# A change to a kernel

A Trainium2 kernel in raw Bass for eight cores. Each change is traced through the code before it is run; then its result is given, and at the end why.

## The inputs

From the reference program:

~~~python
D_MODEL = 1024
BATCH = 32
SEQ = 256
DEPTH = 4
DEC_BATCH = 4
DEC_SEQ = 1024
PAST_LEN = 256
GRID_W = 64
N_HEADS = 16
HEAD_DIM = D_MODEL // N_HEADS
WIN_ROWS_MAX = 8
WIN_COLS = 16
Q_COL_BLOCK = WIN_COLS
K_COL_BLOCK = 2 * WIN_COLS
CONV_WIDTH = 31
D_FF = 4 * D_MODEL
N_MIXERS = 2
N_ATTN = (DEPTH + 1) // 2
N_CONV = DEPTH // 2
RMS_EPS = 1e-6
LN_EPS = 1e-5
kernel_name = "hybrid_natten_conformer_flow_step"
def setup_inputs(seed: int = 0) -> dict:
    key = jax.random.key(seed)
    ks = jax.random.split(key, 21)
    d = D_MODEL
    def nrm(k, shape, s):
        return jax.random.normal(k, shape, jnp.float32) * s
    return {
        "x_prompt": nrm(ks[0], (BATCH, SEQ, d), 1.0),
        "x_sample": nrm(ks[1], (DEC_BATCH, DEC_SEQ, d), 1.0),
        "cache_k": nrm(ks[2], (DEC_BATCH, N_ATTN, PAST_LEN, N_HEADS, HEAD_DIM), 1.0),
        "cache_v": nrm(ks[3], (DEC_BATCH, N_ATTN, PAST_LEN, N_HEADS, HEAD_DIM), 1.0),
        "c": nrm(ks[4], (DEC_BATCH, d), 1.0),
        "c_ctx": nrm(ks[5], (d,), 1.0),
        "norm_g": 1.0 + nrm(ks[6], (DEPTH, 2, d), 0.02),
        "w_ada": nrm(ks[7], (DEPTH, d, 6 * d), 0.5 * d ** -0.5),
        "b_ada": nrm(ks[8], (DEPTH, 6 * d), 0.01),
        "w_qkv": nrm(ks[9], (N_ATTN, d, 3 * d), d ** -0.5),
        "w_o": nrm(ks[10], (N_ATTN, d, d), d ** -0.5),
        "rpb": nrm(ks[11], (N_ATTN, N_HEADS, 2 * WIN_ROWS_MAX - 1, 2 * WIN_COLS - 1), 0.1),
        "w_pw1": nrm(ks[12], (N_CONV, d, 2 * d), d ** -0.5),
        "w_dw": nrm(ks[13], (N_CONV, CONV_WIDTH, d), CONV_WIDTH ** -0.5),
        "b_dw": nrm(ks[14], (N_CONV, d), 0.01),
        "conv_ln_g": 1.0 + nrm(ks[15], (N_CONV, d), 0.02),
        "conv_ln_b": nrm(ks[16], (N_CONV, d), 0.01),
        "w_pw2": nrm(ks[17], (N_CONV, d, d), d ** -0.5),
        "w_up": nrm(ks[18], (DEPTH, d, D_FF), d ** -0.5),
        "w_down": nrm(ks[19], (DEPTH, D_FF, d), D_FF ** -0.5),
        "final_g": 1.0 + nrm(ks[20], (d,), 0.02),
    }
~~~

## The kernel

This version passes the check below. Parts that the changes do not touch are left out, as marked.

~~~python
import numpy as np
import concourse.bass as bass
import concourse.mybir as mybir
from concourse.bass_utils import run_bass_kernel_spmd
F32 = mybir.dt.float32
F32R = mybir.dt.float32r
BF16 = mybir.dt.bfloat16
U8 = mybir.dt.uint8
AF = mybir.ActivationFunctionType
ALU = mybir.AluOpType
D = 1024
TOK = 1536
NT = 3
DEPTH = 4
# ... lines 15 to 33 left out
        for hf in range(2):
# ... lines 35 to 39 left out
NPIECE = len(piece_plan())
PLAN = []
def tile_kf(w, f0, nf):
    return np.ascontiguousarray(
        w[:, f0:f0 + nf].reshape(8, 128, nf).transpose(1, 0, 2)).reshape(128, 8 * nf)
def build_wall(inp):
    wall = np.empty((NPIECE, 128, 4096), np.float32)
    for n, (kind, l, j) in enumerate(PLAN):
        i = l // 2
# ... lines 49 to 55 stand in the diff
            wall[n] = tile_kf(inp["w_o"][i], j * 512, 512)
        elif kind == "pw1":
            w = inp["w_pw1"][i]
            cols = np.concatenate([np.arange(256 * j, 256 * j + 256),
                                   1024 + np.arange(256 * j, 256 * j + 256)])
            wall[n] = tile_kf(w[:, cols], 0, 512)
        elif kind == "pw2":
            wall[n] = tile_kf(inp["w_pw2"][i], j * 512, 512)
        elif kind == "up":
            wall[n] = tile_kf(inp["w_up"][l], j * 512, 512)
        elif kind == "down":
            hf, jj = divmod(j, 4)
# ... lines 68 to 83 left out
def chunk_rows(c):
    out = []
    for rq in range(16):
        rs = row_start(rq)
        if rs <= 2 * c + 1 and rs + 7 >= 2 * c:
            out.append(rq)
    return out
# ... lines 91 to 172 left out
    def __init__(self, name, init=None):
# ... lines 174 to 176 left out
    def events(self):
        ev = dict(self.r)
        if self.w is not None:
            s, v = self.w
            if ev.get(s, 0) < v:
                ev[s] = v
        return ev
class Eng:
# ... lines 185 to 187 left out
        self.items = []
        self.waited = {}
    def need(self, sem, val):
        if self.waited.get(sem, 0) >= val:
            return
        self.waited[sem] = val
        self.items.append(("wait", sem, val))
class Prog:
# ... lines 196 to 199 left out
    def new_sem(self, name):
        s = Sem(None, name)
        self.sems.append(s)
        return s
    def add_engine(self, name):
        self.eng[name] = Eng(name, self.new_sem("e_" + name))
    def _deps(self, eng, reads, writes, extra):
        for r in reads:
            if r.w is not None:
                s, v = r.w
                if s is eng.sem and eng.name == "pe":
                    continue
                eng.need(s, v)
        for w in writes:
            if w.w is not None:
                s, v = w.w
                if not (s is eng.sem and eng.name == "pe"):
                    eng.need(s, v)
            for s, v in w.r.items():
                if s is eng.sem and eng.name == "pe":
                    continue
                eng.need(s, v)
        for s, v in extra:
            if s is eng.sem:
                continue
            eng.need(s, v)
    def op(self, ename, fn, reads=(), writes=(), extra=()):
# ... lines 227 to 230 left out
        eng.items.append(("op", fn, eng.sem, 1))
# ... lines 232 to 238 left out
    def dma(self, qname, fn, sem, reads=(), writes=(), extra=()):
# ... lines 240 to 243 left out
        eng.items.append(("op", fn, sem, 16))
        for r in reads:
            if r.r.get(sem, 0) < ev[1]:
# ... lines 247 to 251 left out
    def emit(self):
        nc = self.nc
        from contextlib import ExitStack
        with ExitStack() as st:
            for s in self.sems:
                s.h = st.enter_context(nc.semaphore(s.name))
            block = st.enter_context(nc.Block())
            def runner(eng):
                def body(e):
                    for it in eng.items:
                        if it[0] == "wait":
                            e.wait_ge(it[1].h, it[2])
                        else:
                            ins = it[1](e)
                            ins.then_inc(it[2].h, it[3])
# ... lines 267 to 277 left out
        self.live = []
        self.inherit = {}
        self.off = 0
        self.n = 0
    def reset(self):
        for r in self.live:
            for s, v in r.events().items():
                if self.inherit.get(s, 0) < v:
                    self.inherit[s] = v
        self.live = []
        self.off = 0
    def view(self, off, nbytes, dtype):
        return self.t[:, off:off + nbytes].bitcast(dtype)
    def alloc(self, nbytes, dtype, name=None):
        nbytes = (nbytes + 31) // 32 * 32
        assert self.off + nbytes <= self.nbytes, (self.name, name, self.off, nbytes, self.nbytes)
        ap = self.t[:, self.off:self.off + nbytes].bitcast(dtype)
        self.last_off = self.off
        self.off += nbytes
        self.n += 1
        r = Res(f"{self.name}_{name}_{self.n}", init=self.inherit)
        self.live.append(r)
        return ap, r
def build_program():
    nc = bass.Bass("TRN2", target_bir_lowering=False)
    xT_d = nc.dram_tensor("xT", [D, TOK], F32, kind="ExternalInput").ap()
    wall_d = nc.dram_tensor("wall", [NPIECE, 128, 4096], F32, kind="ExternalInput").ap()
    vec_d = nc.dram_tensor("vecs", [128, NV], F32, kind="ExternalInput").ap()
    rpb_h = nc.dram_tensor("rpbp", [2, 7696], F32, kind="ExternalInput")
    ckT_d = nc.dram_tensor("ckT", [2, D, 256], F32, kind="ExternalInput").ap()
    cv_d = nc.dram_tensor("cv", [2, 256, D], F32, kind="ExternalInput").ap()
# ... lines 309 to 312 left out
    kT_d = nc.dram_tensor("kTo", [2, D, TOK], F32, kind="ExternalOutput").ap()
    vo_d = nc.dram_tensor("vo", [2, TOK, D], F32, kind="ExternalOutput").ap()
    P = Prog(nc)
# ... lines 316 to 319 left out
    hT = nc.alloc_sbuf_tensor("hTs", [128, 8, TOK], BF16)
    hT_r = [[Res(f"h{t}_{c}") for c in range(8)] for t in range(NT)]
    vecs = nc.alloc_sbuf_tensor("vecs_s", [128, NV], F32)
    vecs_r = Res("vecs")
    mods = [nc.alloc_sbuf_tensor(f"mod{n}", [128, 48, 2], F32) for n in range(2)]
    mods_r = [[Res(f"mod{n}_{j}") for j in range(12)] for n in range(2)]
    coefs = [nc.alloc_sbuf_tensor(f"coef{n}", [128, 2, 8, 2], F32) for n in range(2)]
    coefs_r = [[Res(f"coef{n}_{k}") for k in range(2)] for n in range(2)]
    cur = {"mod": mods[0], "mod_r": mods_r[0], "coef": coefs[0], "coef_r": coefs_r[0]}
    scond = nc.alloc_sbuf_tensor("scond", [128, 8, 2], BF16)
    scond_r = Res("scond")
    cst = nc.alloc_sbuf_tensor("cst_s", [128, 32], BF16)
    bmask = cst[:, 0:32]
    wr = nc.alloc_sbuf_tensor("wr", [128, 1152], BF16)
# ... lines 334 to 339 stand in the diff
    NSLOT = 3
    ring = [nc.alloc_sbuf_tensor(f"ring{i}", [128, 4096], BF16) for i in range(NSLOT)]
    ring_r = [Res(f"ring{i}") for i in range(NSLOT)]
    ring_sem = [P.new_sem(f"ringsem{i}") for i in range(NSLOT)]
    big = Region(nc, "big", 77824)
    scr = Region(nc, "scr", 28928)
    ps = [nc.alloc_psum_tensor(f"ps{i}", [128, 512], F32) for i in range(8)]
    ps_r = [Res(f"ps{i}") for i in range(8)]
    def V(name, n=1, j=0):
        o = VOFF[name] + j
        return vecs[:, o:o + n]
    st = {"next_load": 0, "next_use": 0, "psi": 0}
    def load_piece():
# ... lines 353 to 357 left out
        P.dma("pool", lambda e, n=n, s=s: e.dma_start(out=ring[s][:, :], in_=wall_d[n],
                                                      max_dma_last_dim=8192),
              ring_sem[s], writes=[ring_r[s]])
    def use_piece(kind, l, j):
        n = st["next_use"]
        PLAN.append((kind, l, j))
        st["next_use"] += 1
        return n % NSLOT
    def done_piece():
        load_piece()
    for _ in range(NSLOT):
        load_piece()
    held = set()
    def next_ps(lo=0, hi=8):
        for _ in range(9):
            i = st["psi"]
            if i < lo or i >= hi:
                i = lo
            st["psi"] = i + 1
            if i not in held:
                return i
        assert False
    sem_v = P.new_sem("ld_vecs")
    P.dma("sp", lambda e: e.dma_start(out=vecs[:, :], in_=vec_d), sem_v, writes=[vecs_r])
    sem_x = [P.new_sem(f"ld_x{t}") for t in range(NT)]
    for t in range(NT):
        P.dma("sp", lambda e, t=t: e.dma_start(
            out=xT[:, :, t * 512:(t + 1) * 512],
            in_=xT_d.rearrange("(c p) t -> p c t", p=128)[:, :, t * 512:(t + 1) * 512]),
            sem_x[t], writes=[xT_r[c][t] for c in range(8)],
            extra=[[], [(ring_sem[1], 16)], [(ring_sem[1], 32)]][t])
# ... lines 389 to 394 stand in the diff
    sem_cst = P.new_sem("ld_cst")
    P.dma("pool", lambda e: e.dma_start(out=cst[:, :], in_=cs_d), sem_cst, writes=[cst_r])
    sem_wr = P.new_sem("ld_wr")
    def load_wr(i):
        P.dma("pool", lambda e: e.dma_start(out=wr[:, :], in_=ct_d[i]), sem_wr, writes=[wr_r])
    load_wr(0)
    out_sems = []
    ada = {}
    ada_q = []
    def adaln_begin(l):
        ada_q.extend((l, j) for j in range(12))
    def adaln_piece():
# ... lines 407 to 409 left out
        pi = next_ps(0, 4) if st.get("in_attn") else next_ps()
        s = use_piece("ada", l, j)
        def fn(e):
            ins = None
            for fc in range(4):
                col = fc * 2
                for kc in range(8):
                    ins = e.matmul(ps[pi][:, col:col + 2],
                                   lhsT=ring[s][:, kc * 512 + fc * 128:kc * 512 + fc * 128 + 128],
                                   rhs=scond[:, kc, :], start=(kc == 0), stop=(kc == 7))
            return ins
# ... lines 421 to 443 left out
    def tick(rate=1):
        for it in pend:
            it[0] -= 1
        while pend and pend[0][0] <= 0:
            pend.pop(0)[1]()
        for _ in range(rate):
            if bq:
                bq.pop(0)[1]()
# ... lines 452 to 458 left out
    def ensure_h(t):
        while any(it[1] == t for it in ntiles):
            if any(it[0] == t for it in bq):
                bq.pop(0)[1]()
            else:
                pend.pop(0)[1]()
    ntiles = []
    def norm_begin(kind, l=None, k=None, banks=(5, 6, 7)):
        flush_deferred()
        scr.reset()
        ctx = {"kind": kind, "l": l, "k": k, "n": 0, "m": 0, "q": 0, "cnt": [0] * NT}
# ... lines 470 to 472 left out
        if kind == "final":
            ctx["stg"] = [scr.alloc(2048, F32, f"stg{i}") for i in range(4)]
            ctx["stg_sem"] = [P.new_sem(f"fin_st{i}") for i in range(4)]
            out_sems.extend(ctx["stg_sem"])
# ... lines 477 to 479 left out
        ntiles.extend((id(ctx), t) for t in range(NT))
# ... lines 481 to 483 left out
    def norm_chunk(ctx, c, t, lag=3):
        bk = ctx["bk"][t]
        sq, sq_r = ctx["sq"][ctx["q"] % 6]
# ... lines 487 to 522 left out
    def norm_out(ctx, c, t):
        tsl = slice(t * 512, (t + 1) * 512)
        ta, ta_r = ctx["last"]
        if ctx["kind"] == "final":
            q = ctx["m"] % 4
            ctx["m"] += 1
            sg, sg_r = ctx["stg"][q]
            ssem = ctx["stg_sem"][q]
# ... lines 531 to 533 left out
            P.dma("sp", lambda e: e.dma_start(
                out=yT_d[c * 128:(c + 1) * 128, tsl], in_=sg[:, :]), ssem, reads=[sg_r])
        else:
            k, s_ = ctx["k"], slot_of(t)
            sh0 = 0 if k == 0 else 24
            cf, md = ctx["coef"], ctx["mod"]
            P.op("act", lambda e: e.activation(
                out=hT[:, c, tsl], in_=ta[:, :], func=AF.Identity,
                scale=cf[:, k, c, s_:s_ + 1], bias=md[:, sh0 + c, s_:s_ + 1]),
                reads=[ta_r, ctx["coef_r"][k], ctx["mod_r"][(sh0 + c) // 4]], writes=[hT_r[t][c]])
# ... lines 544 to 556 stand in the diff
                    pi = next_ps()
                    def fn(e, s=s, fc=fc, t=t, pi=pi):
                        ins = None
                        w = ring[s][:, :].rearrange("p (k f) -> p k f", k=nk)
                        fw = 4096 // nk // fc_per_piece
                        for kc in range(nk):
                            ins = e.matmul(ps[pi][:, :], lhsT=w[:, kc, fc * fw:(fc + 1) * fw],
                                           rhs=src[:, kc, t * 512:(t + 1) * 512],
                                           start=(kc == 0), stop=(kc == nk - 1))
                        return ins
# ... lines 567 to 572 left out
    def linear_fm_t(kind, l, npieces, src, src_r, evac):
        slots = [use_piece(kind, l, j) for j in range(npieces)]
        for t in range(NT):
            for j in range(npieces):
                s = slots[j]
                for fc in range(4):
                    pi = next_ps()
                    def fn(e, s=s, fc=fc, t=t, pi=pi):
                        ins = None
                        for kc in range(8):
                            ins = e.matmul(ps[pi][:, :],
                                           lhsT=ring[s][:, kc * 512 + fc * 128:kc * 512 + fc * 128 + 128],
                                           rhs=src[:, kc, t * 512:(t + 1) * 512],
                                           start=(kc == 0), stop=(kc == 7))
                        return ins
# ... lines 588 to 592 left out
    def resid_evac(gate_chunk0, nctx=None, lag=3):
        def evac(j, fc, t, pi, per_piece=4):
# ... lines 595 to 605 left out
    def mlp(l):
        big.reset()
        hid, _ = big.alloc(16 * TOK * 2, BF16, "hid")
# ... lines 609 to 613 left out
        cnt = {"n": 0}
        hook = adaln_piece
        if l + 1 < DEPTH:
            adaln_begin(l + 1)
        for hf in range(2):
# ... lines 619 to 628 left out
            nctx = None
            if hf == 1:
                nctx = norm_begin("mod", l + 1, 0) if l + 1 < DEPTH else norm_begin("final")
            g2 = resid_evac(40, nctx, 2)
            def down_evac(j, fc, t, pi):
                g2(j, fc, t, pi, per_piece=2)
            linear_fm("down", l, 4, 16, hid, hid_r, down_evac, fc_per_piece=2, j0=hf * 4, hook=hook,
                      rate=3)
    def final_norm():
        flush_deferred()
# ... lines 639 to 748 stand in the diff
                        ins = e.matmul(ps[pi][:, :], lhsT=hT[:, kc, b * 128:(b + 1) * 128],
                                       rhs=ring[s][:, kc * 512:(kc + 1) * 512],
# ... lines 751 to 835 stand in the diff
                rs_ = row_start(rq)
# ... lines 837 to 900 stand in the diff
                    ins = b.mm_s(e)
                for b in blks:
                    if b.mm_g is not None:
                        ins = b.mm_g(e)
                return ins
            reads = []
            for b in blks:
# ... lines 908 to 945 stand in the diff
                _, o_i, s_i, blks = ent
# ... lines 947 to 1001 stand in the diff
        big.reset()
        vv, _ = big.alloc(NG * NTAU * 4, F32, "v")
        vv = vv.rearrange("p (c f t) -> p c f t", c=8, f=4)
        v_r = [[Res(f"v{c}_{f}", init=big.inherit) for f in range(4)] for c in range(8)]
        for c in range(8):
            big.live.extend(v_r[c])
        tail_off = big.off
        uS = []
# ... lines 1010 to 1017 left out
        sg = [big.alloc(2048, F32, f"sig{n}") for n in range(2)]
# ... lines 1019 to 1023 left out
        for n in range(2):
# ... lines 1025 to 1027 left out
            up2.append((ap.rearrange("p (g w) -> p g w", g=8), parts, P.new_sem(f"cvs{l}_{n}")))
# ... lines 1029 to 1036 left out
        cnt = {"n": 0}
# ... lines 1038 to 1088 left out
        SMB, SQB = 6, 7
# ... lines 1090 to 1092 left out
                def fn(e, src=src, bk=bk):
                    ins = None
                    for t in range(NT):
                        ins = e.matmul(ps[bk][32 * t:32 * t + 32, :],
                                       lhsT=ones_b[:, 0:32], rhs=src[:, :, t * 128:(t + 1) * 128],
                                       start=(ch == 0), stop=(ch == 7), skip_group_check=True)
                    return ins
# ... lines 1100 to 1143 left out
                    def fn(e, s=s, fc=fc, t=t, pi=pi):
                        ins = None
                        for kc in range(8):
                            ins = e.matmul(ps[pi][:, :],
                                           lhsT=ring[s][:, kc * 512 + fc * 128:kc * 512 + fc * 128 + 128],
                                           rhs=hT[:, kc, t * 512:(t + 1) * 512],
                                           start=(kc == 0), stop=(kc == 7))
                        return ins
# ... lines 1152 to 1165 left out
        for _ in range(4):
# ... lines 1167 to 1256 left out
            def fn(e):
                ins = None
                for kc in range(k0, k1):
                    ins = e.matmul(ps[pi][:, :],
                                   lhsT=ring[s][:, kc * 512 + fc * 128:kc * 512 + fc * 128 + 128],
                                   rhs=hT[:, kc, t * 512:(t + 1) * 512],
                                   start=(kc == 0), stop=(kc == 7))
                return ins
            P.op("pe", fn, reads=[ring_r[s]] + hT_r[t] + hc_r[t][k0:k1], writes=[ps_r[pi]])
        nctx = norm_begin("mod", l, 1, banks=(3, SMB, SQB))
# ... lines 1267 to 1286 left out
        for kc in range(8):
            for fch in range(4):
                pw2_mm(0, fch, fch, kc, kc + 1)
        for fch in range(4):
            gate(fch, 0, fch)
        for fch in range(4):
# ... lines 1293 to 1316 left out
    def late_x():
        norm_whole(2)
# ... lines 1319 to 1333 left out
    sp = P.eng["sp"]
# ... lines 1335 to 1341 left out
    inp = {k: np.asarray(v) for k, v in inp.items()}
# ... lines 1343 to 1345 left out
    wall = build_wall(inp)
# ... lines 1347 to 1349 left out
    for core in range(8):
# ... lines 1351 to 1360 left out
    for core in range(8):
        sb, pB, pA = roles[core]
# ... lines 1363 to 1384 left out
    nk = np.empty((32, 2, 256, 16, 64), np.float32)
    nv = np.empty((32, 2, 256, 16, 64), np.float32)
    for core in range(8):
        sb, pB, pA = roles[core]
# ... lines 1389 to 1403 left out
~~~

## The check

Each version is built for the chip and then run in the instruction-level simulator with its race detector on. The run must end, and the outputs must be finite and agree with the reference within bounds. A version can fail by a data race, a semaphore race, a deadlock, NaN or inf, wrong values, a read of memory that it has not written, or a refusal by the build. The simulator fills memory that was never written with NaN and refuses most reads of bytes that still belong to an earlier tile.

## Change 1, to the kernel above

~~~diff
--- before.py
+++ after.py
@@ -49,7 +49,10 @@
         if kind == "ada":
             wall[n] = tile_kf(inp["w_ada"][l], j * 512, 512)
         elif kind == "qk":
-            wall[n] = tile_kf(inp["w_qkv"][i], j * 512, 512)
+            w = inp["w_qkv"][i]
+            cols = np.concatenate([o + 256 * j + 128 * m + np.arange(128)
+                                   for m in range(2) for o in (0, 1024)])
+            wall[n] = tile_kf(w[:, cols], 0, 512)
         elif kind == "v":
             wall[n] = tile_kf(inp["w_qkv"][i], 2048 + j * 512, 512)
         elif kind == "o":
@@ -334,6 +337,7 @@
     wr_r = Res("wr")
     cst_r = Res("cst")
     ones_b = nc.alloc_sbuf_tensor("onesb", [128, 128], BF16)
+    ones_c = nc.alloc_sbuf_tensor("onesc", [128, 64], BF16)
     sel = nc.alloc_sbuf_tensor("sel", [128, 128], F32)
     Jb = nc.alloc_sbuf_tensor("Jb", [128, 64], BF16)
     const_r = Res("const")
@@ -389,6 +393,9 @@
     P.op("dve", lambda e: e.tensor_copy(out=Jb[:, :], in_=V("J", 64)), reads=[vecs_r], writes=[const_r])
     P.op("pool", lambda e: e.memset(ones_b[:, :], 1.0), writes=[const_r])
     P.op("pool", lambda e: e.memset(sel[:, :], 1.0 / 32), writes=[const_r])
+    P.op("dve", lambda e: e.tensor_scalar(out=ones_c[:, :], in0=ones_b[:, 0:64], scalar1=V("flag"),
+                                          scalar2=None, op0=ALU.mult),
+         reads=[vecs_r, const_r], writes=[const_r])
     P.op("act", lambda e: e.activation(out=scond[:, :, :].rearrange("p c s -> p (c s)"),
                                        in_=V("cond", 16), func=AF.Silu),
          reads=[vecs_r], writes=[scond_r])
@@ -544,13 +551,10 @@
         if c == 7:
             ntiles.remove((id(ctx), t))
             held.discard(ctx["bk"][t])
-    def linear_fm(kind, l, npieces, nk, src, src_r, evac, fc_per_piece=4, j0=0, hook=None, rate=1,
-                  pre=None):
+    def linear_fm(kind, l, npieces, nk, src, src_r, evac, fc_per_piece=4, j0=0, hook=None, rate=1):
         for j in range(npieces):
             s = use_piece(kind, l, j0 + j)
             for t in range(NT):
-                if pre and (j, t) in pre:
-                    pre[(j, t)]()
                 if src is hT:
                     ensure_h(t)
                 for fc in range(fc_per_piece):
@@ -639,110 +643,95 @@
     def attn_layer(l):
         i = l // 2
         big.reset()
-        qkT, _ = big.alloc(16 * TOK * 2, BF16, "qkT")
-        qkT = qkT.rearrange("p (c t) -> p c t", c=16)
-        qk_r = [[Res(f"qk{c}_{t}", init=big.inherit) for t in range(NT)] for c in range(16)]
+        qb, kb, q_r, k_r = [], [], [], []
+        for n in range(2):
+            for lst, rl, nm in ((qb, q_r, "q"), (kb, k_r, "k")):
+                ap, _ = big.alloc(TOK * 2, BF16, f"{nm}{n}")
+                lst.append(ap)
+                rl.append([Res(f"{nm}{n}_{t}", init=big.inherit) for t in range(NT)])
+                big.live.extend(rl[-1])
         Vb, _ = big.alloc(12 * 1024 * 2, BF16, "Vb")
         Vb = Vb.rearrange("p (b f) -> p b f", b=12)
         V_r = [Res(f"V{b}", init=big.inherit) for b in range(12)]
-        for c in range(16):
-            big.live.extend(qk_r[c])
         big.live.extend(V_r)
+        aT, _ = big.alloc(8 * TOK * 2, BF16, "aT")
+        aT = aT.rearrange("p (c t) -> p c t", c=8)
+        aT_r = [[Res(f"a{t}_{c}", init=big.inherit) for c in range(8)] for t in range(NT)]
+        for t in range(NT):
+            big.live.extend(aT_r[t])
         gt, gt_r = big.alloc(2048 * 2, BF16, "gtab")
         sem_gt = P.new_sem(f"gt{l}")
         P.dma("pool", lambda e: e.dma_start(out=gt[0:16, :], in_=gt_d), sem_gt, writes=[gt_r])
         P.dma("pool", lambda e: e.dma_start(out=gt[64:80, :], in_=gt_d), sem_gt, writes=[gt_r])
+        ckT, ckT_r = big.alloc(8 * 256 * 2, BF16, "ckT")
+        ckT = ckT.rearrange("p (c k) -> p c k", c=8)
+        cvb, cvb_r = big.alloc(2 * 1024 * 2, BF16, "cvb")
+        cvb = cvb.rearrange("p (c f) -> p c f", c=2)
+        kst = [big.alloc(2048, F32, f"kst{n}") for n in range(2)]
+        NZ, NPT = 4, 8
+        zb = []
+        vst = []
         scr.reset()
-        G = []
-        for n in range(4):
-            ap, r = scr.alloc(2048, F32, f"G{n}")
-            G.append((ap, r, scr.last_off))
-        zb = [(G[0][0], G[0][1]), (G[1][0], G[1][1])]
-        pT = []
-        for n in (2, 3):
-            bfv = scr.view(G[n][2], 2048, BF16)
-            for hh in range(2):
-                r = Res(f"pT{n}_{hh}", init=scr.inherit)
-                scr.live.append(r)
-                pT.append((bfv[:, hh * 512:(hh + 1) * 512], r))
-        stg = [(G[0][0], [G[0][1]]), (G[1][0], [G[1][1]]),
-               (G[2][0], [pT[0][1], pT[1][1]]), (G[3][0], [pT[2][1], pT[3][1]])]
-        stg_sem = [P.new_sem(f"st{l}_{n}") for n in range(4)]
-        out_sems.extend(stg_sem)
-        cnt = {"n": 0}
+        for n in range(NZ):
+            ap, r = scr.alloc(2048, F32, f"z{n}")
+            zb.append((ap, r))
+            vst.append((ap, r))
+        pT = [scr.alloc(1024, BF16, f"pT{n}") for n in range(NPT)]
+        st_sem = [P.new_sem(f"st{l}_{n}") for n in range(NZ + 2)]
+        out_sems.extend(st_sem)
+        cnt = {"n": 0, "k": 0}
         Tb = [scr.alloc(16 * 64 * 2, BF16, f"T{n}") for n in range(4)]
         Hks = []
         for n in range(2):
             hk, hk_r = scr.alloc(17 * 64 * 2, BF16, f"hank{n}")
             Hks.append((hk.rearrange("p (a b) -> p a b", a=17), hk_r, P.new_sem(f"hk{l}_{n}")))
-        ckT, ckT_r = scr.alloc(8 * 256 * 2, BF16, "ckT")
-        ckT = ckT.rearrange("p (c k) -> p c k", c=8)
-        cvb, cvb_r = scr.alloc(2 * 1024 * 2, BF16, "cvb")
-        cvb = cvb.rearrange("p (c f) -> p c f", c=2)
         sem_ck = P.new_sem(f"ck{l}")
         sem_cv = P.new_sem(f"cv{l}")
-        P.dma("pool", lambda e: e.dma_start(
-            out=ckT[:, :, :], in_=ckT_d[i].rearrange("(c p) k -> p c k", p=128)),
-            sem_ck, writes=[ckT_r])
-        P.dma("pool", lambda e: e.dma_start(
-            out=cvb[:, :, :], in_=cv_d[i].rearrange("(c p) f -> p c f", p=128)),
-            sem_cv, writes=[cvb_r])
+        def load_ctx():
+            P.dma("pool", lambda e: e.dma_start(
+                out=ckT[:, :, :], in_=ckT_d[i].rearrange("(c p) k -> p c k", p=128)),
+                sem_ck, writes=[ckT_r])
+            P.dma("pool", lambda e: e.dma_start(
+                out=cvb[:, :, :], in_=cv_d[i].rearrange("(c p) f -> p c f", p=128)),
+                sem_cv, writes=[cvb_r])
         cn = {"z": 0, "p": 0}
         def hankel_load(h):
             src = bass.AP(rpb_h, i * 7696 + 128 + (h * 15 - 1) * 31 - 48, [[1, 64], [31, 17], [1, 64]])
             Hk, Hk_r, hk_sem = Hks[h % 2]
             P.dma("pool", lambda e: e.dma_start(out=Hk[0:64, :, :], in_=src), hk_sem, writes=[Hk_r])
-        def build_T(h, slot, load=True):
-            Tt, Tt_r = Tb[slot]
-            Tt = Tt.rearrange("p (o q) -> p o q", o=16)
+        def T_slot(h):
+            Tt, Tt_r = Tb[h % 4]
+            return Tt.rearrange("p (o q) -> p o q", o=16), Tt_r
+        def build_T(h, half):
+            Tt, Tt_r = T_slot(h)
             Hk, Hk_r, hk_sem = Hks[h % 2]
-            if load:
-                hankel_load(h)
-            for half in range(2):
-                pi = next_ps(0, 4)
-                def fn(e, half=half, pi=pi):
-                    ins = None
-                    for oo in range(8):
-                        a0 = half * 8 + oo
-                        ins = e.matmul(ps[pi][:, (7 - oo) * 64:(8 - oo) * 64],
-                                       lhsT=Hk[0:64, a0:a0 + 2, :].rearrange("p a b -> p (a b)"),
-                                       rhs=Jb[0:64, :], start=True, stop=True)
-                    return ins
-                P.op("pe", fn, reads=[Hk_r, const_r], writes=[ps_r[pi]])
-                P.op("dve", lambda e, half=half, pi=pi: e.tensor_tensor(
-                    out=Tt[:, (1 - half) * 8:(2 - half) * 8, :],
-                    in0=ps[pi][:, :].rearrange("p (o q) -> p o q", o=8),
-                    in1=V("cmask", 64).unsqueeze(1).to_broadcast([128, 8, 64]), op=ALU.add),
-                    reads=[ps_r[pi], vecs_r], writes=[Tt_r])
-            return Tt, Tt_r
+            pi = next_ps(0, 4)
+            def fn(e):
+                ins = None
+                for oo in range(8):
+                    a0 = half * 8 + oo
+                    ins = e.matmul(ps[pi][:, (7 - oo) * 64:(8 - oo) * 64],
+                                   lhsT=Hk[0:64, a0:a0 + 2, :].rearrange("p a b -> p (a b)"),
+                                   rhs=Jb[0:64, :], start=True, stop=True)
+                return ins
+            P.op("pe", fn, reads=[Hk_r, const_r], writes=[ps_r[pi]])
+            P.op("dve", lambda e: e.tensor_tensor(
+                out=Tt[:, (1 - half) * 8:(2 - half) * 8, :],
+                in0=ps[pi][:, :].rearrange("p (o q) -> p o q", o=8),
+                in1=V("cmask", 64).unsqueeze(1).to_broadcast([128, 8, 64]), op=ALU.add),
+                reads=[ps_r[pi], vecs_r], writes=[Tt_r])
         hankel_load(0)
         hankel_load(1)
-        def qk_evac(j, fc, t, pi):
-            fch = j * 4 + fc
-            if fch < 8:
-                P.op("act", lambda e: e.activation(out=qkT[:, fch, t * 512:(t + 1) * 512],
-                                                   in_=ps[pi][:, :], func=AF.Copy, scale=0.125),
-                     reads=[ps_r[pi]], writes=[qk_r[fch][t]])
-            else:
-                n = cnt["n"] % 4
-                cnt["n"] += 1
-                sg, sg_r = stg[n]
-                P.op("dve", lambda e: e.tensor_copy(out=sg[:, :], in_=ps[pi][:, :]),
-                     reads=[ps_r[pi]], writes=sg_r)
-                P.op("act", lambda e: e.activation(out=qkT[:, fch, t * 512:(t + 1) * 512],
-                                                   in_=sg[:, :], func=AF.Copy),
-                     reads=sg_r, writes=[qk_r[fch][t]])
-                kc = fch - 8
-                P.dma("sp", lambda e: e.dma_start(
-                    out=kT_d[i, kc * 128:(kc + 1) * 128, t * 512:(t + 1) * 512], in_=sg[:, :]),
-                    stg_sem[n], reads=sg_r)
-        linear_fm("qk", l, 4, 8, hT, hT_r, qk_evac, pre={(0, 1): late_x} if l == 0 else None)
-        T_first = [build_T(0, 0, load=False), build_T(1, 1, load=False)]
+        load_ctx()
         for j in range(2):
             s = use_piece("v", l, j)
             for b in range(12):
+                t = b // 4
+                if l == 0 and j == 0 and b == 4:
+                    late_x()
+                if b % 4 == 0:
+                    ensure_h(t)
                 pi = next_ps()
-                t = b // 4
                 def fn(e, s=s, b=b, pi=pi):
                     ins = None
                     for kc in range(8):
@@ -751,85 +740,119 @@
                                        start=(kc == 0), stop=(kc == 7))
                     return ins
                 P.op("pe", fn, reads=[ring_r[s]] + hT_r[t], writes=[ps_r[pi]])
-                n = cnt["n"] % 4
+                n = cnt["n"] % NZ
                 cnt["n"] += 1
-                sg, sg_r = stg[n]
+                sg, sg_r = vst[n]
                 P.op("dve", lambda e, sg=sg, pi=pi: e.tensor_copy(out=sg[:, :], in_=ps[pi][:, :]),
-                     reads=[ps_r[pi]], writes=sg_r)
+                     reads=[ps_r[pi]], writes=[sg_r])
                 P.op("act", lambda e, sg=sg, b=b, j=j: e.activation(
                     out=Vb[:, b, j * 512:(j + 1) * 512], in_=sg[:, :], func=AF.Copy),
-                    reads=sg_r, writes=[V_r[b]])
+                    reads=[sg_r], writes=[V_r[b]])
                 P.dma("sp", lambda e, sg=sg, b=b, j=j: e.dma_start(
                     out=vo_d[i, b * 128:(b + 1) * 128, j * 512:(j + 1) * 512], in_=sg[:, :]),
-                    stg_sem[n], reads=sg_r)
+                    st_sem[n], reads=[sg_r])
+                tick()
             done_piece()
+        qk_slot = {}
+        def qk_group(hp, which, t, pro):
+            if hp // 2 not in qk_slot:
+                qk_slot[hp // 2] = use_piece("qk", l, hp // 2)
+            s = qk_slot[hp // 2]
+            fc = 2 * (hp % 2) + which
+            pi = next_ps(0, 4)
+            def fn(e):
+                ins = None
+                for kc in range(8):
+                    ins = e.matmul(ps[pi][:, :],
+                                   lhsT=ring[s][:, kc * 512 + fc * 128:kc * 512 + fc * 128 + 128],
+                                   rhs=hT[:, kc, t * 512:(t + 1) * 512],
+                                   start=(kc == 0), stop=(kc == 7))
+                return ins
+            P.op("pe", fn, reads=[ring_r[s]] + hT_r[t], writes=[ps_r[pi]])
+            tsl = slice(t * 512, (t + 1) * 512)
+            if which == 0:
+                P.op("dve", lambda e: e.tensor_scalar(
+                    out=qb[hp % 2][:, tsl], in0=ps[pi][:, :], scalar1=0.125, scalar2=None, op0=ALU.mult),
+                    reads=[ps_r[pi]], writes=[q_r[hp % 2][t]])
+            else:
+                n = cnt["k"] % 2
+                cnt["k"] += 1
+                sg, sg_r = kst[n]
+                P.op("dve", lambda e: e.tensor_copy(out=sg[:, :], in_=ps[pi][:, :]),
+                     reads=[ps_r[pi]], writes=[sg_r])
+                P.op("act" if pro else "pool", (lambda e: e.activation(
+                    out=kb[hp % 2][:, tsl], in_=sg[:, :], func=AF.Copy)) if pro else
+                    (lambda e: e.tensor_copy(out=kb[hp % 2][:, tsl], in_=sg[:, :])),
+                    reads=[sg_r], writes=[k_r[hp % 2][t]])
+                P.dma("sp", lambda e: e.dma_start(
+                    out=kT_d[i, hp * 128:(hp + 1) * 128, tsl], in_=sg[:, :]),
+                    st_sem[NZ + n], reads=[sg_r])
+        for h in range(2):
+            for half in range(2):
+                build_T(h, half)
+        for t in range(NT):
+            for w in range(2):
+                qk_group(0, w, t, True)
         OA = [4, 5]
         SA = [6, 7]
-        def finish_pair(o_i, s_i, hp, col0, ncol, tq):
-            rc, rc_r = zb[cn["z"] % 2]
+        def finish_pair(o_i, s_i, hp, col0, tq):
+            rc, rc_r = zb[cn["z"] % NZ]
             cn["z"] += 1
-            P.op("act", lambda e: e.activation(out=rc[:, 0:ncol], in_=ps[s_i][:, 0:ncol], func=AF.Ln),
+            P.op("act", lambda e: e.activation(out=rc[:, :], in_=ps[s_i][:, :], func=AF.Ln),
                  reads=[ps_r[s_i]], writes=[rc_r])
-            P.op("act", lambda e: e.activation(out=rc[:, 0:ncol], in_=rc[:, 0:ncol], func=AF.Exp,
-                                               scale=-1.0),
+            P.op("act", lambda e: e.activation(out=rc[:, :], in_=rc[:, :], func=AF.Exp, scale=-1.0),
                  reads=[rc_r], writes=[rc_r])
             P.op("dve", lambda e: e.tensor_tensor(
-                out=hT[:, hp, col0:col0 + ncol], in0=ps[o_i][:, 0:ncol], in1=rc[:, 0:ncol],
-                op=ALU.mult),
-                reads=[ps_r[o_i], rc_r], writes=[hT_r[tq][hp]])
+                out=aT[:, hp, col0:col0 + 512], in0=ps[o_i][:, :], in1=rc[:, :], op=ALU.mult),
+                reads=[ps_r[o_i], rc_r], writes=[aT_r[tq][hp]])
         def pv_pair(o_i, s_i, args):
             def fn(e):
                 ins = None
-                for (pb, vsrc, vsrc_r, ptile, ptile_r, c0, n, first) in args:
+                for (pb, vsrc, vsrc_r, on, ptile, ptile_r, c0, n, first) in args:
                     ins = e.matmul(ps[o_i][pb:pb + 64, c0:c0 + n], lhsT=vsrc, rhs=ptile[:, 0:n],
                                    start=first, stop=True, skip_group_check=True)
-                for (pb, vsrc, vsrc_r, ptile, ptile_r, c0, n, first) in args:
-                    ins = e.matmul(ps[s_i][pb:pb + 64, c0:c0 + n], lhsT=ones_b[:, 0:64],
+                for (pb, vsrc, vsrc_r, on, ptile, ptile_r, c0, n, first) in args:
+                    ins = e.matmul(ps[s_i][pb:pb + 64, c0:c0 + n], lhsT=on,
                                    rhs=ptile[:, 0:n], start=first, stop=True, skip_group_check=True)
                 return ins
             reads = [const_r]
             for a in args:
-                reads += [a[2], a[4]]
+                reads += [a[2], a[5]]
             P.op("pe", fn, reads=reads, writes=[ps_r[o_i], ps_r[s_i]])
         class Blk:
             pass
-        def ctx_block(o_i, s_i, hp, qh, par, lc, first):
+        def exp_to(b, src, src_r, n):
+            b.pt, b.pt_r = pT[cn["p"] % NPT]
+            cn["p"] += 1
+            pt = b.pt
+            P.op("act", lambda e: e.activation(out=pt[:, 0:n], in_=src[:, 0:n], func=AF.Exp),
+                 reads=[src_r], writes=[b.pt_r])
+        def ctx_block(hp, qh, par, lc):
             b = Blk()
             pb = 64 * par
             h = 2 * hp + par
-            def prep():
-                b.pi = next_ps(0, 4)
-                b.reads = [ckT_r, qk_r[hp][qh]]
-            b.prep = prep
+            b.reads = [ckT_r, q_r[hp % 2][qh]]
             b.mm_s = lambda e: e.matmul(
                 ps[b.pi][:, :], lhsT=ckT[pb:pb + 64, hp, lc * 128:(lc + 1) * 128],
-                rhs=qkT[pb:pb + 64, hp, qh * 512:(qh + 1) * 512], start=True, stop=True)
+                rhs=qb[hp % 2][pb:pb + 64, qh * 512:(qh + 1) * 512], start=True, stop=True)
             b.mm_g = None
-            def post():
-                pi = b.pi
-                b.pt, b.pt_r = pT[cn["p"] % 4]
-                cn["p"] += 1
-                pt = b.pt
-                P.op("act", lambda e: e.activation(
-                    out=pt[:, :], in_=ps[pi][:, :], func=AF.Exp, bias=V("ctxg")),
-                    reads=[ps_r[pi], vecs_r], writes=[b.pt_r])
-            b.post = post
-            b.pvargs = lambda: (pb, cvb[:, lc, h * 64:(h + 1) * 64], cvb_r, b.pt, b.pt_r, 0, 512, first)
+            b.add = None
+            b.exp = lambda: exp_to(b, ps[b.pi], ps_r[b.pi], 512)
+            b.pvargs = lambda: (pb, cvb[:, lc, h * 64:(h + 1) * 64], cvb_r, ones_c[:, :],
+                                b.pt, b.pt_r, 0, 512, lc == 0)
             return b
-        def own_block(o_i, s_i, hp, qh, par, c, rows, Tt, Tt_r):
+        def own_block(hp, qh, par, c, rows):
             b = Blk()
             pb = 64 * par
             h = 2 * hp + par
-            r0, n = rows[0], len(rows) * 64
+            Tt, Tt_r = T_slot(h)
+            r0, k = rows[0], len(rows)
+            n = k * 64
             c0 = (r0 - qh * 8) * 64
-            tk = c // 4
-            def prep():
-                b.pi = next_ps(0, 4)
-                b.reads = [qk_r[8 + hp][tk], qk_r[hp][qh], gt_r]
-            b.prep = prep
+            b.reads = [k_r[hp % 2][c // 4], q_r[hp % 2][qh], gt_r]
             b.mm_s = lambda e: e.matmul(
-                ps[b.pi][:, 0:n], lhsT=qkT[pb:pb + 64, 8 + hp, c * 128:(c + 1) * 128],
-                rhs=qkT[pb:pb + 64, hp, r0 * 64:r0 * 64 + n], start=True, stop=False,
+                ps[b.pi][:, 0:n], lhsT=kb[hp % 2][pb:pb + 64, c * 128:(c + 1) * 128],
+                rhs=qb[hp % 2][pb:pb + 64, r0 * 64:r0 * 64 + n], start=True, stop=False,
                 skip_group_check=True)
             gneed = []
             for rq in rows:
@@ -837,64 +860,49 @@
                 s_ok = all(rs_ <= 2 * c + rl < rs_ + 8 for rl in range(2))
                 gneed.append(not (s_ok and (c // 2) == (rq // 4)))
             gidx = [k_ for k_, x_ in enumerate(gneed) if x_]
+            b.mm_g = None
             if gidx:
                 g0, g1 = gidx[0], gidx[-1] + 1
                 assert all(gneed[g0:g1])
                 b.mm_g = lambda e: e.matmul(
                     ps[b.pi][:, g0 * 64:g1 * 64], lhsT=gt[pb:pb + 16, c * 128:(c + 1) * 128],
-                    rhs=gt[pb:pb + 16, 1024 + (r0 + g0) * 64:1024 + (r0 + g1) * 64], start=False, stop=True,
-                    skip_group_check=True)
-            else:
-                b.mm_g = None
-            def post():
-                pi = b.pi
-                z, z_r = zb[cn["z"] % 2]
+                    rhs=gt[pb:pb + 16, 1024 + (r0 + g0) * 64:1024 + (r0 + g1) * 64], start=False,
+                    stop=True, skip_group_check=True)
+            o0 = 7 - 2 * c + r0
+            assert 0 <= o0 and o0 + k <= 16, (c, r0, k)
+            def add():
+                b.z, b.z_r = zb[cn["z"] % NZ]
                 cn["z"] += 1
-                k = len(rows)
-                o0 = 7 - 2 * c + r0
-                assert 0 <= o0 and o0 + k <= 16, (c, r0, k)
+                z = b.z
                 P.op("dve", lambda e: e.tensor_tensor(
-                    out=z[:, 0:n], in0=ps[pi][:, 0:n],
+                    out=z[:, 0:n], in0=ps[b.pi][:, 0:n],
                     in1=Tt[:, o0:o0 + k, :].rearrange("p o q -> p (o q)"), op=ALU.add),
-                    reads=[ps_r[pi], Tt_r], writes=[z_r])
-                b.pt, b.pt_r = pT[cn["p"] % 4]
-                cn["p"] += 1
-                pt = b.pt
-                P.op("act", lambda e: e.activation(out=pt[:, 0:n], in_=z[:, 0:n], func=AF.Exp),
-                     reads=[z_r], writes=[b.pt_r])
-            b.post = post
-            b.pvargs = lambda: (pb, Vb[:, c, h * 64:(h + 1) * 64], V_r[c], b.pt, b.pt_r, c0, n, False)
+                    reads=[ps_r[b.pi], Tt_r], writes=[b.z_r])
+            b.add = add
+            b.exp = lambda: exp_to(b, b.z, b.z_r, n)
+            b.pvargs = lambda: (pb, Vb[:, c, h * 64:(h + 1) * 64], V_r[c], ones_b[:, 0:64],
+                                b.pt, b.pt_r, c0, n, False)
             return b
-        def slotb_block(o_i, s_i, hp, par, sq, kc):
+        def slotb_block(hp, par, sq, kc):
             b = Blk()
             pb = 64 * par
             h = 2 * hp + par
             q0 = 1024 + sq * 256
             k0 = q0 + kc * 128
             vb_i = k0 // 128
-            def prep():
-                b.pi = next_ps(0, 4)
-                b.reads = [qk_r[8 + hp][2], qk_r[hp][2]]
-            b.prep = prep
+            b.reads = [k_r[hp % 2][2], q_r[hp % 2][2]]
             b.mm_s = lambda e: e.matmul(
-                ps[b.pi][:, 0:256], lhsT=qkT[pb:pb + 64, 8 + hp, k0:k0 + 128],
-                rhs=qkT[pb:pb + 64, hp, q0:q0 + 256], start=True, stop=True)
+                ps[b.pi][:, 0:256], lhsT=kb[hp % 2][pb:pb + 64, k0:k0 + 128],
+                rhs=qb[hp % 2][pb:pb + 64, q0:q0 + 256], start=True, stop=True)
             b.mm_g = None
-            def post():
-                pi = b.pi
-                b.pt, b.pt_r = pT[cn["p"] % 4]
-                cn["p"] += 1
-                pt = b.pt
-                P.op("act", lambda e: e.activation(
-                    out=pt[:, 0:256], in_=ps[pi][:, 0:256], func=AF.Exp),
-                    reads=[ps_r[pi]], writes=[b.pt_r])
-            b.post = post
-            b.pvargs = lambda: (pb, Vb[:, vb_i, h * 64:(h + 1) * 64], V_r[vb_i], b.pt, b.pt_r,
-                                sq * 256, 256, kc == 0)
+            b.add = None
+            b.exp = lambda: exp_to(b, ps[b.pi], ps_r[b.pi], 256)
+            b.pvargs = lambda: (pb, Vb[:, vb_i, h * 64:(h + 1) * 64], V_r[vb_i], ones_b[:, 0:64],
+                                b.pt, b.pt_r, sq * 256, 256, kc == 0)
             return b
         def emit_scores(blks):
             for b in blks:
-                b.prep()
+                b.pi = next_ps(0, 4)
             def fn(e):
                 ins = None
                 for b in blks:
@@ -908,38 +916,12 @@
                 reads += b.reads
             P.op("pe", fn, reads=reads, writes=[ps_r[b.pi] for b in blks])
             for b in blks:
-                b.post()
-        sched = []
-        npair = 0
-        for hp in range(8):
-            sched.append(("preload", hp))
-            for qh in range(2):
-                if qh == 1:
-                    sched.append(("pre", hp))
-                o_i, s_i = OA[npair % 2], SA[npair % 2]
-                npair += 1
-                for lc in range(2):
-                    sched.append(("step", o_i, s_i, [("ctx", o_i, s_i, hp, qh, par, lc, lc == 0)
-                                                     for par in range(2)]))
-                for c in range(8):
-                    rows = [r for r in chunk_rows(c) if qh * 8 <= r < qh * 8 + 8]
-                    if rows:
-                        sched.append(("step", o_i, s_i, [("own", o_i, s_i, hp, qh, par, c, rows)
-                                                         for par in range(2)]))
-                sched.append(("post", lambda o_i=o_i, s_i=s_i, hp=hp, qh=qh: finish_pair(
-                    o_i, s_i, hp, qh * 512, 512, qh)))
-            sched.append(("swap", None))
-            sched.append(("ada", None))
-        for hp in range(8):
-            o_i, s_i = OA[npair % 2], SA[npair % 2]
-            npair += 1
-            for sq in range(2):
-                for kc in range(2):
-                    sched.append(("step", o_i, s_i, [("sb", o_i, s_i, hp, par, sq, kc) for par in range(2)]))
-            sched.append(("post", lambda o_i=o_i, s_i=s_i, hp=hp: finish_pair(o_i, s_i, hp, 1024, 512, 2)))
-        LAG = 1
+                if b.add is not None:
+                    b.add()
+            for b in blks:
+                b.exp()
+        LAG = 3
         pending = []
-        Tstate = {"cur": T_first, "nxt": None}
         def flush_one():
             ent = pending.pop(0)
             if ent[0] == "step":
@@ -947,55 +929,65 @@
                 pv_pair(o_i, s_i, [b.pvargs() for b in blks])
             else:
                 ent[1]()
-        def nsteps():
-            return sum(1 for e_ in pending if e_[0] == "step")
-        for ent in sched:
-            kind = ent[0]
-            if kind == "preload":
-                hpn = ent[1]
-                if hpn + 1 < 8:
-                    hankel_load(2 * hpn + 2)
-                    hankel_load(2 * hpn + 3)
-            elif kind == "pre":
-                hpn = ent[1]
-                if hpn + 1 < 8:
-                    sl = ((hpn + 1) % 2) * 2
-                    Tstate["nxt"] = [build_T(2 * hpn + 2, sl, load=False),
-                                     build_T(2 * hpn + 3, sl + 1, load=False)]
-            elif kind == "swap":
-                if Tstate["nxt"] is not None:
-                    Tstate["cur"] = Tstate["nxt"]
-                    Tstate["nxt"] = None
-            elif kind == "ada":
-                st["in_attn"] = True
+        def settle(n):
+            while sum(1 for e_ in pending if e_[0] == "step") > n:
+                flush_one()
+                while pending and pending[0][0] == "post":
+                    flush_one()
+        npair = 0
+        st["in_attn"] = True
+        for hp in range(8):
+            steps = []
+            for qh in range(2):
+                own = []
+                for c in range(8):
+                    rows = [r for r in chunk_rows(c) if qh * 8 <= r < qh * 8 + 8]
+                    if rows:
+                        own.append(lambda par, qh=qh, c=c, rows=rows: own_block(hp, qh, par, c, rows))
+                ctx = [lambda par, qh=qh, lc=lc: ctx_block(hp, qh, par, lc) for lc in range(2)]
+                steps.append((qh, ctx[:1] + own[:3] + ctx[1:] + own[3:]))
+            steps.append((2, [lambda par, sq=sq, kc=kc: slotb_block(hp, par, sq, kc)
+                              for sq in range(2) for kc in range(2)]))
+            nst = sum(len(x[1]) for x in steps)
+            fills = []
+            if hp < 7:
+                fills = [lambda t=t, w=w: qk_group(hp + 1, w, t, False)
+                         for t in range(NT) for w in range(2)]
+                hankel_load(2 * hp + 2)
+                hankel_load(2 * hp + 3)
+            tbs = [lambda h=2 * hp + 2 + m, hf=hf: build_T(h, hf)
+                   for m in range(2) for hf in range(2)] if hp < 7 else []
+            nf, ntb, q = len(fills), len(tbs), 0
+            for tq, lst in steps:
+                o_i, s_i = OA[npair % 2], SA[npair % 2]
+                npair += 1
+                for mk in lst:
+                    blks = [mk(par) for par in range(2)]
+                    emit_scores(blks)
+                    pending.append(("step", o_i, s_i, blks))
+                    q += 1
+                    while fills and (nf - len(fills) + 0.5) * nst <= q * nf:
+                        fills.pop(0)()
+                    settle(LAG)
+                    if tbs and q >= 3 and (ntb - len(tbs) + 1) * 4 <= q:
+                        tbs.pop(0)()
+                pending.append(("post", lambda o_i=o_i, s_i=s_i, tq=tq: finish_pair(
+                    o_i, s_i, hp, tq * 512, tq)))
+            while fills:
+                fills.pop(0)()
+            while tbs:
+                tbs.pop(0)()
+            if hp % 2 == 0 and hp < 7:
+                done_piece()
+            if ada_q and hp % 2 == 0 and hp < 7:
                 adaln_piece()
-                st["in_attn"] = False
-            elif kind == "post":
-                pending.append(("post", ent[1]))
-            else:
-                _, o_i, s_i, specs = ent
-                blks = []
-                for obj in specs:
-                    tag = obj[0]
-                    if tag == "ctx":
-                        b = ctx_block(*obj[1:])
-                    elif tag == "own":
-                        _, oo, ss, hp, qh, par, c, rows = obj
-                        Tt, Tt_r = Tstate["cur"][par]
-                        b = own_block(oo, ss, hp, qh, par, c, rows, Tt, Tt_r)
-                    else:
-                        b = slotb_block(*obj[1:])
-                    blks.append(b)
-                emit_scores(blks)
-                pending.append(("step", o_i, s_i, blks))
-                while nsteps() > LAG:
-                    flush_one()
-                    while pending and pending[0][0] == "post":
-                        flush_one()
-        while pending:
-            flush_one()
+        settle(0)
+        if ada_q:
+            adaln_piece()
+            adaln_piece()
+        st["in_attn"] = False
         nctx = norm_begin("mod", l, 1)
-        linear_fm_t("o", l, 2, hT, hT_r, resid_evac(16, nctx))
+        linear_fm_t("o", l, 2, aT, aT_r, resid_evac(16, nctx))
     def conv_layer(l):
         i = l // 2
         NG, NTAU, PW = 32, 384, 432
~~~

### Trace

1. Hunks in order.
   - `build_wall` "qk": columns are permuted so that a 512-column piece holds q,k,q,k for two head pairs.
   - New SBUF `ones_c` [128,64] bf16, written by a DVE multiply of `ones_b` by `V("flag")`.
   - `linear_fm` loses `pre`.
   - `attn_layer` buffers: `qb`/`kb` double-buffered per head pair. New `aT` holds the attention output, and `ckT`, `cvb`, `kst` are in `big`. `scr` holds 4 z, 8 pT, 4 T and 2 Hankel tiles.
   - V is computed before q/k, with `late_x` at b == 4. `qk_group` runs as fill work on banks 0-3.
   - Context blocks lose the `ctxg` bias and use `ones_c`. Adds and exps are split.
   - The schedule becomes a loop over `hp` with LAG = 3, and `linear_fm_t` now reads `aT`.

2. Space in `big`: q and k take 4 × 3072 = 12288. `Vb` 24576 gives 36864, and `aT` 24576 gives 61440. `gt` 4096, `ckT` 4096, `cvb` 4096 and `kst` 4096 give 77824, equal to the region. In `scr`: 8192 + 8192 + 8192 + 2 × 2176 = 28928, also equal. Both asserts hold. `ones_c` adds 128 bytes; the whole SBUF total cannot be formed because NV is left out.

3. Does the weight permutation match its reader? For j = 0, m = 0 the columns are q 0-127, k 1024-1151; for m = 1 they are q 128-255, k 1152-1279. `fc = 2 * (hp % 2) + which` gives hp 1, which 1: fc 3, the second k block. The store to rows `hp * 128` agrees.

4. Are ring slots released too early? Piece qk0 serves the hp 0 prologue and the fills for hp 1, which run inside iteration 0. `done_piece()` follows at hp 0. Piece qk1 is taken in iteration 1 and finished in iteration 2, and qk3 is finished in iteration 6. That makes four uses and four releases at hp 0, 2, 4, 6. PLAN is recorded by `use_piece`, so interleaved ada pieces keep their order. Six ada pieces run here where the old loop called eight; the queue contents at entry are partly left out.

5. Score banks: each step takes two of banks 0-3, and `emit_scores` writes `ps_r` of both, so it waits for the earlier add or exp. Output banks 4/5 and sums 6/7 alternate by `npair`. With LAG = 3, up to four steps hold pT tiles, 4 × 2 = 8 = NPT, so no tile is renewed before its `pv_pair` is emitted. The z tiles are consumed by exps emitted in the same call.

6. Accumulation: `lc == 0` is the first step of each context group and starts with `start=True` over all 512 columns. Own blocks and lc 1 pass False and add. For slot B, `kc == 0` starts each 256-column half. The second half's start clears the bits of the first half, whose sum is already complete (kc 1 of sq 0 comes before). By the Trainium skill's PSUM page, clearing touches bits and not data, so this stands.

7. `kb[(hp+1) % 2]` is rewritten in iteration hp by Pool, from `sg`, which DVE writes first. Pool reads `sg` in SBUF, not PSUM, so the operand is legal. The last score readers of that buffer were emitted in iteration hp-1 and sit in `k_r`. T tiles use `h % 4`: iteration 0 reads slots 0 and 1 and builds 2 and 3. These are covered.

8. `scr.reset()` runs before `ensure_h(1)`, and V staging at bytes 0-8191 now starts before the later norms are emitted. Could norm scratch share those bytes? The lines that allocate `ctx["sq"]` are left out, so this stays a possible race and no more.

9. Who writes `aT` before `linear_fm_t("o", ...)` reads it? Only `finish_pair`: `out=aT[:, hp, col0:col0 + 512]`. Its call is deferred: `pending.append(("post", lambda o_i=o_i, s_i=s_i, tq=tq: finish_pair(o_i, s_i, hp, tq * 512, tq)))`. The lambda binds `o_i`, `s_i` and `tq`, but not `hp`. `hp` is the loop variable of `attn_layer` and is looked up when the entry is flushed. The old code had `hp=hp` in both post entries.

10. When is each post flushed? `settle(LAG)` runs only after a step is emitted, and stops at three pending steps.
   - For hp 0, tq 0: its post sits behind three steps. These drain during tq 1, still in iteration 0, so `hp` is 0 and columns 0-511 are right. tq 1 likewise drains during the four slot-B steps: after the first one is appended, one old step leaves; after the third, the last tq 1 step leaves and its post runs. `hp` is still 0.
   - For tq 2: after the fourth slot-B step, three slot-B steps remain pending, then the post is appended. The tail of the iteration runs fills, `done_piece` and `adaln_piece`; none of these calls `settle`.
   - Iteration 1 sets `hp = 1`. Its third step drains the last slot-B step, and the post then runs with `hp` = 1, writing `aT[:, 1, 1024:1536]`.

11. Middle and last trips: hp 3's tq 2 result goes to chunk 4, later overwritten by hp 4's own deferred post going to chunk 5, and so on. hp 6's goes to chunk 7. hp 7's is flushed by `settle(0)` with `hp` still 7 and overwrites chunk 7. So chunks 1-6 of the third token tile hold the preceding head pair's result, and `aT[:, 0, 1024:1536]` has no writer at all.

12. Could other lambdas share the fault? `mk(par)` is called within its iteration and passes `hp` as an argument. The fills bind `t`, `w` and read `hp + 1`, but are emptied before the iteration ends. `build_T` entries bind `h` by default. Only the post is exposed.

13. What is in those missing bytes in layer 0? `aT` starts at byte 36864 of `big`; chunk 0 tile 2 is 38912-39935. Layer 0 attention is the first printed layer user of `big`, and no allocation of this layer overlaps it. `linear_fm_t` at t = 2 reads `src[:, kc, 1024:1536]` for kc 0. `aT_r[2][0]` has no write event, so no wait exists and none could help. The matmul reads unwritten SBUF, which the simulator has filled with NaN.

14. Ranking: the norm scratch overlap is only possible on unseen lines. The unwritten chunk is certain on every schedule and is read in layer 0's output projection. The forecast is a read of never-written memory, which would otherwise surface as NaN in the residual; the shifted head pairs would be wrong values behind it.

Verdict before the run: it reads memory that it has not written, or goes out of bounds (chance of passing: 3 in 100).

### Result

The version failed with a data race.

~~~text
RaceCondition: Single-core race (core 0)
WRITE(scr) without proper synchronization with prior op READ(scr) that updates st0_2 to 16, but this WRITE only waited on st0_2 >= 0. The prior op is SDMA packets on HWDGE queue of SP (qSPDynamicHW) engines 0,1,2,3,4,5,6,7,8,9,10,11,12,13,14,15 (#6 on engine 0).
Prior Instruction I-28681 :  SP DMACopy out=[dt.float32@vo_set+262144:[[1024, 128], [1, 512]]] in=[dt.float32@scr_set+1024:[[7232, 128], [1, 512]]] queue=qSPDynamicHW mode=Copy oob_is_err=True cce_op=AluOpType.bypass single_packet=False ant_dge_precooked=True  update:S[st0_2]+=16
Current Instruction I-18362 : ACT Activation out=[dt.bfloat16@scr_set+2048:[[14464, 128], [1, 512]]] in=[dt.float32@xTs_set+1024:[[12288, 128], [1, 512]], 0, 1, 0] func=ActivationFunctionType.Square  update:S[e_act]++1
~~~

## Trying a fix

Step 8: st0_2 counts block 2's V store, reading scr bytes 4096-6143. Layer 0's Square for token tile 2 reuses 4096-5119 without its event; `kst` in `big` ends the alias and is free then. Steps 9 to 11's unbound `hp` is mended too.

~~~diff
--- before.py
+++ after.py
@@ -671,12 +671,10 @@
         NZ, NPT = 4, 8
         zb = []
-        vst = []
         scr.reset()
         for n in range(NZ):
             ap, r = scr.alloc(2048, F32, f"z{n}")
             zb.append((ap, r))
-            vst.append((ap, r))
         pT = [scr.alloc(1024, BF16, f"pT{n}") for n in range(NPT)]
-        st_sem = [P.new_sem(f"st{l}_{n}") for n in range(NZ + 2)]
+        st_sem = [P.new_sem(f"st{l}_{n}") for n in range(2)]
         out_sems.extend(st_sem)
         cnt = {"n": 0, "k": 0}
@@ -741,7 +739,7 @@
                     return ins
                 P.op("pe", fn, reads=[ring_r[s]] + hT_r[t], writes=[ps_r[pi]])
-                n = cnt["n"] % NZ
+                n = cnt["n"] % 2
                 cnt["n"] += 1
-                sg, sg_r = vst[n]
+                sg, sg_r = kst[n]
                 P.op("dve", lambda e, sg=sg, pi=pi: e.tensor_copy(out=sg[:, :], in_=ps[pi][:, :]),
                      reads=[ps_r[pi]], writes=[sg_r])
@@ -787,5 +785,5 @@
                 P.dma("sp", lambda e: e.dma_start(
                     out=kT_d[i, hp * 128:(hp + 1) * 128, tsl], in_=sg[:, :]),
-                    st_sem[NZ + n], reads=[sg_r])
+                    st_sem[n], reads=[sg_r])
         for h in range(2):
             for half in range(2):
@@ -972,5 +970,5 @@
                     if tbs and q >= 3 and (ntb - len(tbs) + 1) * 4 <= q:
                         tbs.pop(0)()
-                pending.append(("post", lambda o_i=o_i, s_i=s_i, tq=tq: finish_pair(
+                pending.append(("post", lambda o_i=o_i, s_i=s_i, hp=hp, tq=tq: finish_pair(
                     o_i, s_i, hp, tq * 512, tq)))
             while fills:
~~~

V staging leaves the norm's bytes, and its two tiles share resources and semaphores with the later k staging, so every reuse waits. No allocation grows. The default argument gives all 24 posts their own head pair. The remaining z and pT writes follow PE reads of finished `hT`. Left-out lines keep two risks: the values of `flag` and the context arrays, and the two adaptive pieces now left for `mlp`. A pass is likelier than not. Chance of passing: 77 in 100.

The patched version passed the check.

The run confirms that V staged in `kst`, together with `hp=hp`, passes; neither hunk was tested alone, and the patched version was not run on a chip. The patch cures the fault by ending the overlap, and gives up four V staging tiles for two. "now left for `mlp`" guesses at left-out queue lines. The early `scr.reset()` stays: the Hankel tiles still carry its snapshot, and likely only their offset keeps them clear of the norm.

## Why change 1 failed

`self.inherit` is a snapshot taken at `scr.reset()`, so an old `Res` and a new one on the same bytes do not see each other's later events. The passing base also reset early, but called `late_x` before tile t = 1 of the first qk piece. That piece has `fch < 8`, which evacuates to `qkT` without staging.

The second rule is Python's: a deferred lambda looks up a loop variable when it is called, and the base bound `hp=hp` in both posts.

A chip would be exposed too: by the Trainium skill's DMA page, data movement is settled only at the full completion count, so the store could send squares to `vo_d`. Not run on a chip.

The trace in hindsight. Step 8 stood on the fault and dropped it as "a possible race and no more". The printed code went further. `norm_begin` calls `scr.reset()`, and `norm_chunk` takes `ctx["sq"][ctx["q"] % 6]`, so norm scratch most likely starts at the bottom of `scr`. `if l == 0 and j == 0 and b == 4: late_x()` places norm work after four stores from that end of the region. `Region.reset` copies events once.

Steps 9 and 10 found a second real defect by reading: the post lambda lacks `hp`. The patched version binds it with `hp=hp`. The reported run did not show its effect, since the race stopped it.

Step 11 is wrong in saying pair 3's result in chunk 4 is "later overwritten" by pair 4: pair 4's goes to chunk 5, so chunk 4 keeps pair 3's, as that step's own closing sentence says. Step 14 ranked the race below this defect for want of that check.

To carry over. When a change lets new tiles be used while an unfinished, deferred phase still has accesses to the same bytes to emit, whether by a new place or by an earlier turn as here, check whether each side's later accesses are tracked by the other's resources or ordered in another way. A snapshot taken at the reset covers only what was emitted before it.
